# A change to a kernel

A Trainium2 kernel in raw Bass. Each change is traced through the code before it is run; then its result is given, and at the end why.

## The inputs

From the reference program:

~~~python
D_MODEL = 1024
BATCH = 1
SEQ = 256
DEPTH = 1
D_MIX = D_MODEL
D_A = D_MIX // 2
D_B = D_MIX - D_A
A_GROUPS = 8
A_GROUP_DIM = D_A // A_GROUPS
CHUNK = 128
B_HEADS = 8
HEAD_DIM = D_B // B_HEADS
DILATED_BRANCHES = ((128, 1), (512, 4), (2048, 16))
ROPE_THETA = 10000.0
D_IN = 2 * D_A + 3 * D_B
N_KEYS = 128
N_EXPERTS = N_KEYS * N_KEYS
PEER_HEADS = 8
PEER_TOPK = 16
D_KEY = 256
PEER_TOKEN_BLOCK = 128
EPS = 1e-6
DEPTH_2 = 2
CHUNK_2 = 64
QBLOCK = 128
HEAD_DIM_2 = 64
HEADS_A = 8
HEADS_B = 8
WIDTH_A = HEADS_A * HEAD_DIM_2
WIDTH_B = HEADS_B * HEAD_DIM_2
D_MIX_2 = WIDTH_A + WIDTH_B
IDX_HEADS = 8
IDX_DIM = 64
TOPK_MAX = 256
N_BUCKETS = 32
MAX_DISTANCE = 128
ALPHA = (2.0 * DEPTH_2) ** 0.25
DN_BETA = (8.0 * DEPTH_2) ** -0.25
LN_EPS = 1e-5
SPLIT_SIZES = (WIDTH_A, WIDTH_A, WIDTH_A, WIDTH_A,
               WIDTH_B, WIDTH_B, WIDTH_B, WIDTH_B,
               IDX_HEADS * IDX_DIM, IDX_DIM, IDX_HEADS)
N_IN = int(sum(SPLIT_SIZES))
def setup_inputs(seed=0):
    out = dict(first_inputs(seed))
    for name, value in second_inputs(seed + 1).items():
        if name != "x":
            out[name + "_2"] = value
    return out
def setup_inputs(seed=0):
    import zlib
    import numpy as np
    out = dict(_drawn_inputs(seed))
    spreads = {}
    factors = {'ln_v_g': 3.63,
     'ln_v_b': 3.498,
     'b_spatial': 3.227,
     'out_norm_a_g': 3.397,
     'out_norm_b_g': 3.49,
     'norm2_g': 3.085,
     'final_norm_g': 2.819,
     'rel_bias_2': 6.848}
    for name, (base, spread) in spreads.items():
        noise = np.random.default_rng([zlib.crc32(name.encode()), seed]).standard_normal(out[name].shape)
        drawn = base * np.exp(spread * noise) if base else spread * noise
        out[name] = __import__('jax').numpy.asarray(drawn.astype(out[name].dtype))
    for name, factor in factors.items():
        out[name] = (out[name] * factor).astype(out[name].dtype)
    return out
~~~

## The kernel

This version passes the check below. Parts that the changes do not touch are left out, as marked.

~~~python
import math
from contextlib import ExitStack
import numpy as np
import concourse.bass as bass
from concourse import mybir
F32 = mybir.dt.float32
F32R = mybir.dt.float32r
F16 = mybir.dt.float16
U32 = mybir.dt.uint32
ALU = mybir.AluOpType
ACT = mybir.ActivationFunctionType
AX = mybir.AxisListType
P = 128
T = 256
NB = T // P
D = 1024
KC = D // P
HD = 64
NH = 8
NK = 128
TOPK = 16
LAYERS = 2
EPS = 1e-6
LN_EPS = 1e-5
SCALE = HD ** -0.5
ALPHA = (2.0 * LAYERS) ** 0.25
BIG = 1e30
GONE = 3e38
SLOTS = 3
UNIT = 1024
TD = 224
TS = T - TD
HP_END = 2 * TD + TS
U_AHEAD = 74
BEFORE_PICKS = 45
PICKS_MOVED = 55
STAGE = 15
QUADS = TD // 4
AMID = NK - U_AHEAD
FIRST_AMID = 1
DOWN_TURNS = 20
GATE_PARTS = 2
GATE_SCALE = 2.0 ** 14
CLOCK_TURNS = (18, 8)
HOTS_BY_VECTOR = 2
IDX_TOPK = 64
N_PICK = IDX_TOPK // 8
BUCKETS = 32
SPAN = 2 * T
TABLE = NH * SPAN
def constants():
# ... lines 52 to 63 left out
    parts["iota"] = np.tile(np.arange(P), (P, 1))
# ... lines 65 to 80 left out
    where, at = {}, 0
# ... lines 82 to 85 left out
EARLY = 2 * NB * HD + NB * T + SPAN
U_IN = 0
U_OUT = U_IN + 20
U_QUERY = U_OUT + 8
U_PEER1 = U_QUERY + 16
U_AMID = U_PEER1 + U_AHEAD
U_DOWN = U_PEER1 + NK
U_LAYER = U_DOWN + NK
UNITS_PER_LAYER = 9 * 4 + 1 + 8
U_KI = [U_LAYER + layer * UNITS_PER_LAYER + 4 for layer in range(LAYERS)]
TURN_AT = 6 * DOWN_TURNS + 2
FOLD_AT = TURN_AT + 2
PARTS = 3
FIRST_CHUNKS = [4, 5, 6, 7, 0, 1, 2, 3]
FIRST_COLUMN = [7, 6, 0, 2, 3, 4, 1, 5]
GATE_BANKS, UP_BANKS = (2, 0), (3, 1)
GROUPS = P // TS
GATHERS = NK // GROUPS
GATHER_SLOTS = 3
FIRST_ADDED = 6
G_OUT, G_QUERY, G_LAYER, G_PER_LAYER = 5, 7, 11, 12
FIRST_GROUPS = ["q", "k", "v", "v_a", "u_a"]
FIRST_COLUMNS = (2, 3, 4, 1, 0)
def first_plan():
    before = {3: [("relative", 0)], 10: [("turned", 0)], 11: [("scores", 0)], 13: [("scores", 1), ("exps", 0)],
              15: [("probs", 0), ("exps", 1)], 16: [("values", 0), ("moments_v", 0)],
              17: [("probs", 1), ("root_v", 0), ("center_v", 0)], 18: [("values", 1), ("scale_v", 0)]}
    steps = []
    for n in range(4 * len(FIRST_GROUPS)):
        steps += before.get(n, []) + [("unit", n)]
        if n % 4 == 3:
            steps.append(("out", n // 4))
    return steps
OUT_ORDER = [(0, 2), (0, 3), (1, 2), (1, 3), (0, 0), (0, 1), (1, 0), (1, 1)]
OUT_WHOLE = len(OUT_ORDER) - SLOTS
LAYER_OUT = [(0, 0), (0, 1), (1, 0), (0, 2), (0, 3), (1, 1), (1, 2), (1, 3)]
LAYER_WHOLE = len(LAYER_OUT) - SLOTS
LAST_UNIT = 36
LAYER_GROUPS = ["qI", "kI", "qA", "kA", "qB", "kB", "vB", "vA", "gA", "gB"]
def layer_plan():
    before = {6: [("turn_w", 0)], 7: [("index", 0), ("top", 0)], 9: [("index", 1)], 10: [("bias", 0)],
              14: [("stick_z", 0)], 15: [("stick_z", 1)], 16: [("top", 1), ("stick_exp", 0)], 17: [("stick_exp", 1)],
              18: [("stick_ln", 0)], 19: [("stick_ln", 1)],
              20: [("stick_sp", 0), ("stick_sp", 1)], 21: [("tail", 0)], 22: [("tail", 1)],
              23: [("tail_exp", 0), ("scores", 0)], 24: [("tail_exp", 1)], 25: [("exps", 0)],
              27: [("probs", 0), ("bias", 1)], 28: [("values", 0)], 29: [("scores", 1)],
# ... lines 132 to 134 left out
        for part in range(1 if name == "kI" else 4):
# ... lines 136 to 139 left out
def amid_after(quad):
    if quad == QUADS - 1:
        return AMID - 1
    j = quad - FIRST_AMID
    return j if 0 <= j < AMID - 1 else None
def finished_before(quad):
    return min(max(0, quad - FIRST_AMID - 1), AMID - 1)
def gated_before(j):
    return TD if j == AMID - 1 else 4 * min(FIRST_AMID + j + 2, QUADS)
def added_after(col):
    when = [FIRST_ADDED + 18 * k // 5 for k in range(GATHERS)]
    return when.index(col) if col in when else None
def units_through(g):
    if g < G_OUT:
        return U_IN + 4 * (g + 1)
    if g < G_QUERY:
        return U_OUT + 4 * (g - G_OUT + 1)
    if g < G_LAYER:
        return U_QUERY + 4 * (g - G_QUERY + 1)
    layer, j = divmod(g - G_LAYER, G_PER_LAYER)
    return U_LAYER + layer * UNITS_PER_LAYER + (4 if j == 0 else 4 * j + 1)
def seat(h):
    return (h % 2) * (NH // 2) + h // 2
def program(nc, x, consts, cols, rows, wsT, bsT, skT, w_in, w_out, w_query, exp_u, exp_v, w2, w2_ki, w2_wi, w_out2,
            lng2, rel_bias, scratch, skewed, x_kept, out):
    where, _ = constants()
    with ExitStack() as ctx:
        sb = lambda name, shape, dt=F32: ctx.enter_context(nc.sbuf_tensor(name, shape, dt))
        psum = lambda name, shape: ctx.enter_context(nc.psum_tensor(name, shape, F32))
        sem = lambda name: ctx.enter_context(nc.semaphore(name))
        def home(first):
            n = (first - (nc.sbuf_base + 31) // 32 * 32) % 512
            if n:
                sb(f"gap{nc.sbuf_base}", [P, n // 4])
        flat = sb("H", [P, NK * T])
        H = flat[:, 0:NK * TD].rearrange("p (a t) -> p a t", t=TD)
# ... lines 176 to 178 left out
        def const(name):
            first, n = where[name]
            return cst_early[:, first:first + n] if first < EARLY else cst[:, first - EARLY:first - EARLY + n]
        ident, iota, suffix, ones = const("ident"), const("iota"), const("suffix"), const("ones")
# ... lines 183 to 186 left out
        X = sb("X", [P, NB, D])
        home(192)
        XTh = sb("XTh", [P, KC, T], F32R)
        XTl = sb("XTl", [P, KC, T], F32R)
        gain = sb("gain", [P, 4, KC])
        RB = sb("RB", [P, T])
        GF = sb("GF", [KC, P])
# ... lines 194 to 197 left out
        ringh = sb("ringh", [P, SLOTS, UNIT], F32R)
        ringl = sb("ringl", [P, SLOTS, UNIT], F32R)
        stat = sb("stat", [P, NB, 16])
        bn = sb("bn", [P, NB, 2, 6])
        nmax = sb("nmax", [P, NB, NH])
        lsum = sb("lsum", [P, NB, NH])
        rsum = sb("rsum", [P, NB, NH])
        PICKT = sb("PICKT", [P, 3, T])
        gs = sb("gs", [P, NB, 2, NH])
        home(192)
        HP = sb("HP", [P, PARTS, 512], F32R)
        WI = sb("WI", [P, NB, NH])
        zeros = sb("zeros", [P, P])
        primer = sb("primer", [P, 1])
        m8 = sb("m8", [P, 8])
        GP = sb("GP", [P, GATE_PARTS, T], F16)
        ln_eps = sb("ln_eps", [P, 1])
        at = [0]
        def place(n):
            v = flat[:, at[0]:at[0] + n]
            at[0] += n
            assert at[0] <= NK * T
            return v
        XN = place(2048).rearrange("p (b d) -> p b d", b=NB)
        SM = place(2048).rearrange("p (h s) -> p h s", h=NH)
        PT = place(2048).rearrange("p (h k t) -> p h k t", h=NH, k=NB)
        MIX = place(2048).rearrange("p (b d) -> p b d", b=NB)
        shared_end = at[0]
        keysT = place(2 * NK).rearrange("p (a k) -> p a k", a=2)
        UA = place(1024).rearrange("p (b d) -> p b d", b=NB)
        VA = place(1024).rearrange("p (b d) -> p b d", b=NB)
        ATT = place(1024).rearrange("p (b d) -> p b d", b=NB)
        VV = place(1024).rearrange("p (b d) -> p b d", b=NB)
        QK = place(2048).rearrange("p (b d) -> p b d", b=NB)
        QKT = place(2048).rearrange("p (c t) -> p c t", c=KC)
        WST = place(1024).rearrange("p (g q) -> p g q", g=NH)
        LV = place(1024)
        LVG, LVB = LV[:, 0:512], LV[:, 512:1024]
        ROT = place(1024).rearrange("p (n d) -> p n d", n=2)
# ... lines 237 to 241 left out
        FIRST_HOT = halves[:, 0:2 * 4 * P].rearrange("p (s n e) -> p s n e", s=2, n=4)
        GATED_HOT = halves[:, 2 * 4 * P:2 * 4 * P * (1 + GATE_PARTS)].rearrange("p (s n a e) -> p s n a e", s=2, n=4, a=GATE_PARTS)
        at[0] = 60 * TD
        QT = place(4096).rearrange("p (n t) -> p n t", n=2 * NH)
        SS = place(4096).rearrange("p (b n k) -> p b n k", b=NB, n=2 * NH)
        WK = place(4096).rearrange("p (b n k) -> p b n k", b=NB, n=2 * NH)
        CAND = WK.rearrange("p b n k -> p (b n k)").rearrange("p (b h k) -> p b h k", b=NB, h=NH)
        V16 = place(512).rearrange("p (b n k) -> p b n k", b=NB, n=2 * NH)
        IX = place(512).bitcast(U32).rearrange("p (b n k) -> p b n k", b=NB, n=2 * NH)
        IXF = place(512).rearrange("p (b n k) -> p b n k", b=NB, n=2 * NH)
        SC = place(256).rearrange("p (b h k) -> p b h k", b=NB, h=NH)
        CI = place(256).bitcast(U32).rearrange("p (b h k) -> p b h k", b=NB, h=NH)
        CH = IX.rearrange("p b (a h) k -> p a b h k", a=2)
        PICK = place(768).rearrange("p (a b n) -> p a b n", a=3, b=NB)
        CWK = QT.rearrange("p n t -> p (n t)").rearrange("p (b h k) -> p b h k", b=NB, h=NH)
        assert at[0] <= NK * TD
        at[0] = NK * TD
        GATHERED = [place(D) for _ in range(GATHER_SLOTS)]
        ACC = place(D)
        TAIL = ACC[:, 0:2 * STAGE * TS].rearrange("p (s c t) -> p s c t", s=2, c=STAGE)
        EF, E = GATHERED[1][:, 0:P], GATHERED[2].bitcast(U32)[:, 0:2 * P].rearrange("p (a n) -> p a n", a=2)
        IDX = RB[:, 0:64].bitcast(U32).rearrange("p (a n) -> p a n", a=2)
        ZD, GQ, GA, SEL = (RB[:, 32 * n:32 * n + 32] for n in range(2, 6))
        tail_h = nc.dram_tensor("tail_h", (P, NK * TS), F32, kind="Internal").ap()
        at[0] = shared_end
        FT = [place(1024).rearrange("p (c t) -> p c t", c=4) for _ in range(5)]
        QIT, QAT, KAT, QBT, KBT = FT
        KW, KD = place(256), PICKT[:, 2, :]
        TM = [place(1024).rearrange("p (b d) -> p b d", b=NB) for _ in range(4)]
        VAT, GAT, VBT, GBT = TM
        GATE_A, GATE_B = (g.rearrange("p b d -> p (b d)").rearrange("p (c t) -> p c t", c=4) for g in (GAT, GBT))
        MIXT = MIX.rearrange("p b d -> p (b d)").rearrange("p (c t) -> p c t", c=KC)
        Z = place(3072).rearrange("p (h q) -> p h q", h=NH)
        SP_ = place(3072).rearrange("p (h q) -> p h q", h=NH)
        EA = place(3072).rearrange("p (h q) -> p h q", h=NH)
        BT = place(3072).rearrange("p (h c) -> p h c", h=NH)
        BM = XN.rearrange("p b d -> p (b d)").rearrange("p (h s) -> p h s", h=NH)
        SCO = place(768).rearrange("p (n s) -> p n s", n=3)
        MASK = PICKT[:, 0:NB, :]
        FG = SM.rearrange("p h s -> p (h s)")[:, 0:D]
        LNW = place(2048)
        LNG, LNB = LNW[:, 0:D], LNW[:, D:2 * D]
        XTF = XN.rearrange("p b d -> p (b d)").rearrange("p (c t) -> p c t", c=KC)
        W4 = psum("W4", [P, 4, 512])
        A4 = psum("A4", [P, 4, 512])
        IOTA, TG = A4[:, 0, 0:P], A4[:, 2:4, 0:T]
        CF = W4[:, 3, :].rearrange("p (a b h k) -> p a b h k", a=2, b=NB, h=NH)
        EQ = A4[:, :, :].rearrange("p b n -> p (b n)").rearrange("p (h k j) -> p h k j", h=NH, k=TOPK)
        SECOND = A4[:, 0, 0:P].rearrange("p (h k) -> p h k", h=NH)
        W8 = W4[:, :, :].rearrange("p b (c t) -> p (b c) t", c=2)
        A8 = A4[:, :, :].rearrange("p b (c t) -> p (b c) t", c=2)
        DOWN = [W4[:, 0, :], W4[:, 1, :], W4[:, 2, :], W4[:, 3, :], A4[:, 2, :], A4[:, 3, :], A4[:, 0, :], A4[:, 1, :]]
# ... lines 294 to 304 left out
        tr_done, tr_act, tr_dve = sem("tr_done"), sem("tr_act"), sem("tr_dve")
# ... lines 306 to 316 left out
        h_final, xt_kept, v_done, v_back, end_gain = (sem(n) for n in ("h_final", "xt_kept", "v_done", "v_back", "end_gain"))
# ... lines 318 to 335 left out
        hi_done, lo_done, tr_lo = sem("hi_done"), sem("lo_done"), sem("tr_lo")
# ... lines 337 to 340 left out
        hh_done, hl_done = sem("hh_done"), sem("hl_done")
# ... lines 342 to 346 left out
            def load(src):
                u = unit[0]
                if u >= SLOTS:
                    sp.wait_ge(lo_done, u - SLOTS + 1)
                sp.dma_start(ring[:, u % SLOTS, :], src).then_inc(slot_in[u % SLOTS], 16)
                unit[0] += 1
# ... lines 353 to 403 left out
            def split_low(u):
                slot = u % SLOTS
                pool.wait_ge(hi_done, u + 1)
                pool.tensor_tensor(ringl[:, slot, :], ring[:, slot, :], ringh[:, slot, :].bitcast(F32), ALU.subtract)\
                    .then_inc(lo_done, 1)
# ... lines 409 to 436 left out
            def gather_rows(g):
                pool.indirect_dma_start(GATHERED[g % GATHER_SLOTS], None, exp_v.rearrange("a b d -> (a b) d"),
                                        bass.IndirectOffsetOnAxis(IDX[:, 0, g:g + 1], axis=0))\
                    .then_inc(gath_in[g % GATHER_SLOTS], 16)
            def gather_kept(g):
                pool.indirect_dma_start(ZD[:, g:g + 1], None, bass.AP(tail_h.tensor, 0, [[1, P * NK * TS], [1, 1]]),
                                        bass.IndirectOffsetOnAxis(IDX[:, 1, g:g + 1], axis=0))\
                    .then_inc(zd_in[g % GATHER_SLOTS], 16)
# ... lines 445 to 471 left out
        def _(pe):
            unit = [0]
            grp = [0]
            def used(ins):
                ins.then_inc(unit_used, 1)
                unit[0] += 1
            def product(dst, stationary, moving, start, stop):
                passes = ((0, 0), (0, 1), (1, 0))
                for n, (a, b) in enumerate(passes):
                    last = pe.matmul(dst, stationary[a], moving[b], start=start and n == 0, stop=stop and n == 2,
                                     skip_group_check=True)
                return last
            def begin_group():
                g = grp[0]
                if g >= 2:
                    pe.wait_ge(grp_free[g % 2], 2 * (g // 2))
                return 2 * (g % 2)
            def end_group():
                grp[0] += 1
# ... lines 491 to 505 left out
            def unit_cols(b0, j, first=None, final=None):
                first, final = j == 0 if first is None else first, j == 3 if final is None else final
                u = unit[0]
                wh, wl = (a[:, u % SLOTS, :].rearrange("p (k n) -> p k n", k=2) for a in (ringh, ringl))
                chunks = [(kk, m) for kk in range(2) for m in range(4)]
                pe.wait_ge(hi_done, u + 1)
                for kk, m in chunks:
                    k, f = 2 * j + kk, slice(m * P, (m + 1) * P)
                    pe.matmul(A8[:, 2 * b0 + m, :], wh[:, kk, f], XTh[:, k, :], start=first and kk == 0 and m % 2 == 0, stop=False,
                              skip_group_check=True)
                    pe.matmul(A8[:, 2 * b0 + m, :], wh[:, kk, f], XTl[:, k, :], start=False, stop=False,
                              skip_group_check=True)
                pe.wait_ge(lo_done, u + 1)
                for kk, m in chunks:
                    k, f = 2 * j + kk, slice(m * P, (m + 1) * P)
                    last = pe.matmul(A8[:, 2 * b0 + m, :], wl[:, kk, f], XTh[:, k, :], start=False,
                                     stop=final and kk == 1 and m % 2 == 1, skip_group_check=True)
                used(last)
            def group_rows(n=None):
                b0 = begin_group()
                for j in range(4):
                    if n is not None:
                        split_chunks(n, j)
                    unit_rows(b0, j)
                end_group()
            def group_cols(n=None):
                b0 = begin_group()
                for j in range(4):
                    if n is not None:
                        split_chunks(n, j)
                    unit_cols(b0, j)
                end_group()
            def keep_clock(spare, src, n):
                for c in range(n):
                    pe.transpose(spare, src[:, (c % KC) * P:(c % KC + 1) * P], ident)
            def transpose_pass(src, ready, before, spare=None):
                for tb in range(NB):
                    pe.wait_ge(ready, before + tb + 1)
                    for c in range(KC):
                        last = pe.transpose(W8[:, c, tb * P:(tb + 1) * P], src[:, tb, c * P:(c + 1) * P], ident)
                        if tb == NB - 1 and c % 2:
                            last.then_inc(tr_done, 1)
                    if spare is not None:
                        keep_clock(spare, src[:, 0, :], CLOCK_TURNS[tb])
            def split_chunks(n, j):
                pe.wait_ge(tr_lo, 4 * n + j + 1)
# ... lines 552 to 608 left out
            def turn_half(half, ready, before):
                for tb in range(NB):
                    pe.wait_ge(ready, before + tb + 1)
                    for c in range(4 * half, 4 * half + 4):
                        last = pe.transpose(W8[:, c, tb * P:(tb + 1) * P], MIX[:, tb, c * P:(c + 1) * P], ident)
                        if tb == NB - 1 and c % 2:
                            last.then_inc(tr_done, 1)
# ... lines 616 to 637 left out
            for n, (half, j) in enumerate(OUT_ORDER[:OUT_WHOLE]):
# ... lines 639 to 641 left out
                if n in (0, 2):
                    pe.wait_ge(grp_free[(G_OUT + half) % 2], 2 * ((G_OUT + half) // 2))
                pe.wait_ge(tr_lo, 4 + (j - 2) % 4 + 1)
                for tb in range(NB):
                    last = rows_part(U_OUT + n, 2 * ((G_OUT + half) % 2), j, tb, n in (0, 2), False)
                used(last)
            for tb in range(NB):
                for n, (half, j) in enumerate(OUT_ORDER[OUT_WHOLE:], OUT_WHOLE):
                    pe.wait_ge(tr_lo, 4 + (j - 2) % 4 + 1)
                    last = rows_part(U_OUT + n, 2 * ((G_OUT + half) % 2), j, tb, False, j == 1)
                    if tb == NB - 1:
# ... lines 653 to 669 left out
            def up_part(slot, dst, chunks):
                for k in chunks:
                    f = slice(k * P, (k + 1) * P)
                    last = product(dst, (ringh[:, slot, f], ringl[:, slot, f]), (XTh[:, k, :], XTl[:, k, :]),
                                   k == 0, k == KC - 1)
                return last
            def up(slot, bank):
                up_part(slot, W4[:, bank, 0:T], range(KC)).then_inc(unit_used, 1)
            def down_chunks(slot, part, chunks, first=False, final=False):
                for m in chunks:
                    f = slice(m * P, (m + 1) * P)
                    if first and m == UP_BANKS[(AMID - 1) % 2]:
                        pe.wait_ge(col_done, AMID)
                    pe.matmul(DOWN[m][:, 0:2 * TD], ringh[:, slot, f], HP[:, part, 0:2 * TD], start=first, stop=False,
                              skip_group_check=True)
                    last = pe.matmul(DOWN[m][:, TD:HP_END], ringl[:, slot, f], HP[:, part, TD:HP_END], start=False, stop=final,
                                     skip_group_check=True)
                    if final and m in FIRST_CHUNKS[1:-1:2]:
                        last.then_inc(pair_done, 1)
                return last
            def down(slot, part, first=False):
                down_chunks(slot, part, FIRST_COLUMN if first else range(KC), first).then_inc(unit_used, 1)
            def ahead(i, s):
                pe.wait_ge(lo_done, SLOTS * i + (U_PEER1 + s + 1))
                pe.wait_ge(u_gelu, SLOTS * i + (s + 1))
                up((U_PEER1 + s) % SLOTS, s)
# ... lines 696 to 706 left out
            pe.wait_ge(end_gain, 16)
            pe.transpose(A8[:, 4, 0:KC], GF[:], ident[0:KC, 0:KC]).then_inc(end_turned, 1)
            for col in range(U_AHEAD - SLOTS, U_AHEAD):
                ahead(col // SLOTS, col % SLOTS)
# ... lines 711 to 731 left out
            pe.wait_ge(lo_done, U_DOWN + 1)
            pe.wait_ge(hl_done, 1)
            down(U_DOWN % SLOTS, 0, first=True)
            pe.wait_ge(lo_done, U_DOWN + 2)
            pe.wait_ge(hl_done, 2)
            down((U_DOWN + 1) % SLOTS, 1)
            with pe.Fori(0, DOWN_TURNS) as i:
                for n in range(2, 8):
                    pe.wait_ge(lo_done, 6 * i + (U_DOWN + n + 1))
                    pe.wait_ge(hl_done, 6 * i + (n + 1))
                    down((U_DOWN + n) % SLOTS, n % PARTS)
            for n in range(6 * DOWN_TURNS + 2, NK):
                pe.wait_ge(lo_done, U_DOWN + n + 1)
                pe.wait_ge(hl_done, n + 1)
                slot, part = (U_DOWN + n) % SLOTS, n % PARTS
                if n < NK - 2:
                    down(slot, part)
                elif n == NK - 2:
                    down_chunks(slot, part, FIRST_CHUNKS[0:2])
                    pe.wait_ge(lo_done, U_LAYER)
                    pe.wait_ge(hl_done, NK)
                    down_chunks((U_DOWN + NK - 1) % SLOTS, (NK - 1) % PARTS, FIRST_CHUNKS[0:2], final=True)
                    down_chunks(slot, part, FIRST_CHUNKS[2:]).then_inc(unit_used, 1)
                else:
                    down_chunks(slot, part, FIRST_CHUNKS[2:], final=True).then_inc(unit_used, 1)
                if n == TURN_AT:
                    pe.wait_ge(x_in, 32)
                    for c in range(KC):
                        for tb in range(NB):
                            pe.matmul(DOWN[c][:, TD + tb * P:TD + (tb + 1) * P], X[:, tb, c * P:(c + 1) * P], ident,
                                      start=False, stop=False, skip_group_check=True)
                if n == FOLD_AT:
                    pe.wait_ge(gath_used, GATHERS)
                    for c in range(KC):
                        pe.matmul(DOWN[c][:, 2 * TD:HP_END], ACC[:, c * P:(c + 1) * P], SEL, start=False, stop=False,
                                  skip_group_check=True)
            unit[0] = U_LAYER
            grp[0] = G_LAYER
            for layer in range(LAYERS):
                if layer:
                    for tb in range(NB):
# ... lines 773 to 780 left out
                def product_out(name):
                    g = g0 + LAYER_GROUPS.index(name)
                    pe.wait_ge(grp_free[g % 2], 2 * (g // 2 + 1))
                for step, arg in layer_plan():
                    r = NB * (layer + 1) + (arg if step in ("scores", "probs", "values") else 0)
                    keys = P * (arg + 1) if step in ("index", "scores") else 0
                    if step == "unit":
                        n, j, part = arg
                        if part == 0:
                            b0 = begin_group()
                            if layer == 0 and j < 2:
                                pe.wait_ge(v_done, 4 * (j + 1))
                            if layer == 0 and LAYER_GROUPS[j] == "kI":
                                pe.wait_ge(rb_ready, 1)
                        if j == 0:
                            split_chunks(3 + 2 * layer, part)
                        if LAYER_GROUPS[j] == "kI":
                            u = unit[0]
# ... lines 799 to 807 left out
                                last = pe.matmul(A4[:, b0, 0:T], wl[:, k, :], XTh[:, k, :], start=False, stop=k == KC - 1,
                                                 skip_group_check=True)
                            used(last)
                        elif layer == 0 and j == 0:
                            unit_cols(b0, FIRST_CHUNKS[2 * part] // 2, part == 0, part == 3)
                            if part == 0:
                                pe.wait_ge(v_done, KC)
                                for tb in range(NB):
                                    for c in range(KC):
                                        last = pe.transpose(W4[:, 2 * tb + c // 4, (c % 4) * P:(c % 4 + 1) * P],
                                                            XTF[:, c, tb * P:(tb + 1) * P], ident)
                                    last.then_inc(v_back, 1)
                            if part == 2:
# ... lines 821 to 933 left out
        def _(act):
            steps = [0]
            squares = [0]
            def step(ins):
                ins.then_inc(act_step, 1)
                steps[0] += 1
                act.wait_ge(act_step, steps[0])
            def rms(tb, src, junk, width, slot):
                step(act.activation(junk, src, ACT.Square, accum_out=stat[:, tb, slot:slot + 1]))
                step(act.activation(stat[:, tb, slot + 1:slot + 2], stat[:, tb, slot:slot + 1], ACT.Copy,
                                    scale=1.0 / width, bias=EPS))
                act.activation(stat[:, tb, slot + 2:slot + 3], stat[:, tb, slot + 1:slot + 2], ACT.Sqrt)\
                    .then_inc(sqrt_done, 1)
            split = [0]
            def split_high(end):
                for u in range(split[0], end):
                    act.wait_ge(slot_in[u % SLOTS], 16 * (u // SLOTS + 1))
                    if u >= SLOTS:
                        act.wait_ge(unit_used, u - SLOTS + 1)
                    if u in U_KI:
                        act.wait_ge(late_in, 32)
                        raw = ring[:, u % SLOTS, :].rearrange("p (k n) -> p k n", k=KC)
                        act.activation(raw[:, :, HD:HD + NH], w_idx[:, U_KI.index(u), :, :], ACT.Copy).then_inc(wi_set, 1)
                        act.wait_ge(wi_set, U_KI.index(u) + 1)
                    act.activation(ringh[:, u % SLOTS, :], ring[:, u % SLOTS, :], ACT.Copy).then_inc(hi_done, 1)
                split[0] = end
            def group_done(g):
                split_high(units_through(g) + 2)
                act.wait_ge(unit_used, units_through(g))
            def transposed_high(n, g, chunks=range(KC), seen=0):
                for at, c in enumerate(chunks, seen):
                    act.wait_ge(tr_done, KC // 2 * n + at // 2 + 1)
                    scale = 1.0 if g is None else gain[:, g, c:c + 1]
                    act.activation(XTh[:, c, :], W8[:, c, :], ACT.Copy, scale=scale).then_inc(tr_act, 1)
# ... lines 968 to 1029 left out
            for tb in range(NB):
# ... lines 1031 to 1033 left out
                step(act.activation(XN[:, tb, 0:512], X[:, tb, 0:512], ACT.Square, accum_out=stat[:, tb, 0:1]))
                act.activation(stat[:, tb, 7:8], stat[:, tb, 0:1], ACT.Copy, scale=1.0 / D, bias=EPS).then_inc(half_sq, 1)
                act.wait_ge(grp_free[(G_OUT + 1) % 2], 2 * ((G_OUT + 1) // 2) + tb + 1)
                act.activation(XN[:, tb, 512:1024], X[:, tb, 512:1024], ACT.Square, accum_out=stat[:, tb, 4:5])\
# ... lines 1038 to 1050 left out
            for tb in range(NB):
                act.wait_ge(keys_done, tb + 1)
                act.activation(SS[:, tb, 0:8, :].rearrange("p n k -> p (n k)"),
                               (W4, A4)[tb][:, 0:2, :].rearrange("p a b -> p (a b)"), ACT.Copy).then_inc(keys_act, 1)
            act.nop().then_inc(u_gelu, SLOTS)
            step(act.activation(primer[:, 0:1], zeros[:, 0:1], ACT.Gelu_apprx_tanh))
            def ahead_high(col):
                u = U_PEER1 + col + SLOTS
                act.wait_ge(slot_in[u % SLOTS], 16 * (u // SLOTS + 1))
                act.activation(ringh[:, u % SLOTS, :], ring[:, u % SLOTS, :], ACT.Copy).then_inc(hi_done, 1)
            def tail_gelu(col, src):
                n, c = divmod(col, STAGE)
                if c == 0 and n >= 2:
                    act.wait_ge(tail_out[n % 2], 16 * (n // 2))
                act.activation(TAIL[:, n % 2, c, :], src[:, TD:T], ACT.Gelu_apprx_tanh).then_inc(tail_set, 1)
            def keep_tail(n):
                cols = min(STAGE, NK - n * STAGE)
                act.wait_ge(tail_set, n * STAGE + cols)
                act.dma_start(tail_h[:, n * STAGE * TS:(n * STAGE + cols) * TS],
                              TAIL[:, n % 2, 0:cols, :].rearrange("p c t -> p (c t)")).then_inc(tail_out[n % 2], 16)
            def ahead_gelu(col):
                tail_gelu(col, W4[:, col % SLOTS, :])
                act.activation(H[:, col, :], W4[:, col % SLOTS, 0:TD], ACT.Gelu_apprx_tanh).then_inc(u_gelu, 1)
            def ahead(col):
                act.wait_ge(unit_used, U_PEER1 + col + 1)
                ahead_high(col)
                if col and col % STAGE == 0:
                    keep_tail(col // STAGE - 1)
                ahead_gelu(col)
            act.activation(HP[:, :, 2 * TD:HP_END], zeros[:, 0:TS].unsqueeze(1).broadcast_to([P, PARTS, TS]), ACT.Copy)
            for col in range(BEFORE_PICKS):
                ahead(col)
            for tb in range(NB):
                act.wait_ge(gmax_ready, tb + 1)
                act.activation(PICK[:, 2, tb, :], PICK[:, 2, tb, :], ACT.Exp).then_inc(gexp_done, 1)
            for col in range(BEFORE_PICKS, U_AHEAD - SLOTS):
                ahead(col)
                q = col - PICKS_MOVED
                if 0 <= q < GROUPS:
                    act.wait_ge(idx_set, 1)
                    act.dma_start(IDX[q * TS:(q + 1) * TS, :, :], E[P - TS:P, :, q * GATHERS:(q + 1) * GATHERS]).then_inc(idx_in, 16)
                    act.wait_ge(pick_ready, NB)
                    act.dma_start(GQ[q * TS:(q + 1) * TS, :], PICK[P - TS:P, 2, 1, q * GATHERS:(q + 1) * GATHERS])\
# ... lines 1094 to 1097 left out
            act.wait_ge(end_turned, 1)
            act.activation(gain[:, 3, :], A8[:, 4, 0:KC], ACT.Copy).then_inc(end_kept, 1)
            act.wait_ge(rest_in, 16)
            act.wait_ge(pickT_ready, 1)
            act.activation(IOTA, iota, ACT.Copy).then_inc(iota_set, 1)
            def last_hots(quad):
                for n in range(HOTS_BY_VECTOR, 4):
                    tt = 4 * quad + n
                    act.activation(FIRST_HOT[:, quad % 2, n, :], iota, ACT.Abs, scale=-1.0, bias=PICKT[:, 0, tt:tt + 1])\
                        .then_inc(hot_abs, 1)
                act.wait_ge(hot_abs, (4 - HOTS_BY_VECTOR) * (quad + 1))
                hot = FIRST_HOT[:, quad % 2, HOTS_BY_VECTOR:4, :]
                act.activation(hot, hot, ACT.Relu, scale=-1.0, bias=1.0).then_inc(hot_act, 1)
            def copy_gates(quad):
                c = U_AHEAD + finished_before(quad)
                act.wait_ge(gate_dve, quad + 3)
                act.activation(H[:, c:NK, 4 * quad:4 * quad + 4],
                               W4[:, GATE_BANKS[quad % 2], :].rearrange("p (t e) -> p e t", t=4)[:, c:NK, :],
                               ACT.Copy, scale=1.0 / GATE_SCALE).then_inc(gate_act, 1)
            act.nop().then_inc(gate_act, 2)
            act.wait_ge(x_saved, 16)
            def column_high(col, part):
                act.wait_ge(h_final, col + 1)
                act.activation(HP[:, part, TD:2 * TD], H[:, bass.ds(col, 1), :].rearrange("p a t -> p (a t)"), ACT.Copy)\
                    .then_inc(hh_done, 1)
            def next_high(unit, slot_count, slot):
                act.wait_ge(unit_used, unit)
                act.wait_ge(slot_in[slot], slot_count)
                act.activation(ringh[:, slot, :], ring[:, slot, :], ACT.Copy).then_inc(hi_done, 1)
# ... lines 1127 to 1164 left out
                    column_high(6 * i + (n + PARTS), n % PARTS)
                    next_high(6 * i + (U_DOWN + n + 1), 32 * i + 16 * (u // SLOTS + 1), u % SLOTS)
            step(act.activation(primer[:, 0:1], zeros[:, 0:1], ACT.Sqrt))
            for n in range(6 * DOWN_TURNS, NK - 1):
                u = U_DOWN + n + SLOTS
                act.wait_ge(unit_used, U_DOWN + n + 1)
                if n == TURN_AT:
                    act.wait_ge(hl_done, -(-KC * T // TD))
                    act.activation(XTF[:, :, TD:T], zeros[:, 0:TS].unsqueeze(1).broadcast_to([P, KC, TS]), ACT.Copy)
                if n + PARTS < NK:
                    column_high(n + PARTS, n % PARTS)
                next_high(U_DOWN + n + 1, 16 * (u // SLOTS + 1), u % SLOTS)
            split[0] = U_LAYER + SLOTS - 1
            act.wait_ge(end_kept, 1)
            for p in range(KC // 2 + 1):
                if p < KC // 2 - 1:
                    act.wait_ge(pair_done, p + 1)
                elif p == KC // 2 - 1:
                    act.wait_ge(unit_used, U_LAYER)
                high = range(2) if p == 0 else range(2 * p - 2, 2 * p) if p > 1 else ()
                for c in FIRST_CHUNKS[2 * p:2 * p + 2]:
                    act.activation(XTF[:, c, 0:TD], DOWN[c][:, 0:TD], ACT.Copy).then_inc(xt_kept, 1)
                for at in high:
                    c = FIRST_CHUNKS[at]
                    act.wait_ge(v_done, at + 1)
                    act.activation(XTh[:, c, :], XTF[:, c, :], ACT.Copy, scale=gain[:, 3, c:c + 1]).then_inc(tr_act, 1)
                if p == KC // 2 - 1:
                    split_high(U_LAYER + SLOTS)
            for tb in range(NB):
                act.wait_ge(v_back, tb + 1)
                rms(tb, W4[:, 2 * tb:2 * tb + 2, :].rearrange("p a b -> p (a b)"), MIX[:, tb, :], D, 0)
            for layer in range(LAYERS):
                g0 = G_LAYER + G_PER_LAYER * layer
                if layer:
# ... lines 1199 to 1201 left out
                def mix_high(chunks):
                    for c in chunks:
                        if c < KC // 2:
                            act.wait_ge(stick_out, NB * layer + c // 2 + 1)
                        else:
                            act.wait_ge(mix_ready, NB * (layer + 1))
                        act.activation(XTh[:, c, :], MIXT[:, c, :], ACT.Copy).then_inc(tr_act, 1)
                for step_name, arg in layer_plan():
                    r = NB * (layer + 1) + (arg if step_name in ("exps", "probs") else 0)
                    if step_name == "unit":
                        split_high(U_LAYER + UNITS_PER_LAYER * layer + arg[0] + SLOTS)
                        if arg[0] == LAST_UNIT:
                            act.wait_ge(unit_used, U_LAYER + UNITS_PER_LAYER * layer + LAST_UNIT)
                            mix_high(range(4))
                        if layer == 0 and arg[0] == 2:
                            act.wait_ge(rb_done, 1)
                            act.activation(RB[:, :], A4[:, 0, 0:T], ACT.Copy).then_inc(rb_ready, 1)
                    elif step_name == "out":
                        name, g = LAYER_GROUPS[arg], g0 + arg
                        act.wait_ge(unit_used, units_through(g))
                        if name == "kI":
                            if layer:
                                act.activation(KW, A4[:, 2 * (g % 2), 0:T], ACT.Copy).then_inc(grp_free[g % 2], 1)
                            act.wait_ge(grp_free[g % 2], 2 * (g // 2) + 1)
                            act.dma_start(KD[HD:P, :], KW[0:HD, :]).then_inc(kd_in, 16)
                        elif layer == 0 and name[0] in "qk":
                            pass
                        elif name[0] in "qkg":
                            for b in range(2):
# ... lines 1231 to 1233 left out
                                act.activation(destination[name][:, 2 * b:2 * b + 2, :], A8[:, c, :],
                                               ACT.Silu if name[0] == "g" else ACT.Copy).then_inc(grp_free[g % 2], 1)
                        else:
                            for tb in range(NB):
# ... lines 1238 to 1284 left out
        def _(dve):
            steps = [0]
            roots = [0]
            def step(ins):
                ins.then_inc(dve_step, 1)
                steps[0] += 1
                dve.wait_ge(dve_step, steps[0])
            def inverse_root(tb, slot):
                roots[0] += 1
                dve.wait_ge(sqrt_done, roots[0])
                step(dve.reciprocal(stat[:, tb, slot + 3:slot + 4], stat[:, tb, slot + 2:slot + 3]))
                return stat[:, tb, slot + 3:slot + 4]
            def transposed_low(n, g, chunks=range(KC)):
                for at, c in enumerate(chunks):
                    dve.wait_ge(tr_act, high_seen[0] + 2 * (at // 2) + 2)
                    scale = 1.0 if g is None else gain[:, g, c:c + 1]
                    ins = dve.scalar_tensor_tensor(out=XTl[:, c, :], in0=W8[:, c, :], scalar=scale,
                                                   in1=XTh[:, c, :].bitcast(F32), op0=ALU.mult, op1=ALU.subtract)
                    if c % 2:
                        ins.then_inc(tr_lo, 1)
                high_seen[0] += len(chunks)
# ... lines 1306 to 1496 left out
            def hots(quad):
                first, s = 4 * quad, quad % 2
                for n in range(4):
                    tt = slice(first + n, first + n + 1)
                    dve.scalar_tensor_tensor(out=GATED_HOT[:, s, n, :, :],
                                             in0=IOTA.unsqueeze(1).broadcast_to([P, GATE_PARTS, P]), scalar=PICKT[:, 1, tt],
                                             in1=GP[:, :, tt].broadcast_to([P, GATE_PARTS, P]),
                                             op0=ALU.is_equal, op1=ALU.mult)
                k = HOTS_BY_VECTOR
                dve.tensor_tensor(FIRST_HOT[:, s, 0:k, :], IOTA.unsqueeze(1).broadcast_to([P, k, P]),
                                  PICKT[:, 0, first:first + k].unsqueeze(2).broadcast_to([P, k, P]), ALU.is_equal)\
                    .then_inc(hot_ready, 1)
            def apply_gates(quad):
                c = U_AHEAD + finished_before(quad)
                if c > U_AHEAD:
                    dve.wait_ge(col_done, c - U_AHEAD)
                h = H[:, 0:c, 4 * quad:4 * quad + 4]
                dve.scalar_tensor_tensor(out=h, in0=W4[:, GATE_BANKS[quad % 2], :].rearrange("p (t e) -> p e t", t=4)[:, 0:c, :],
                                         scalar=1.0 / GATE_SCALE, in1=h, op0=ALU.mult, op1=ALU.mult).then_inc(gate_dve, 1)
            def finish_amid(j):
                col, gated = U_AHEAD + j, gated_before(j)
                dve.wait_ge(amid_gelu, j + 1)
                if gated < TD:
                    dve.wait_ge(rest_gelu, j + 1)
                dve.wait_ge(gate_act, 2 + gated // 4)
                dve.tensor_tensor(H[:, col, 0:gated], TG[:, j % 2, 0:gated], H[:, col, 0:gated], ALU.mult)\
                    .then_inc(col_done, 1)
# ... lines 1524 to 1535 left out
            def next_low(unit, slot):
                dve.wait_ge(hi_done, unit)
                dve.tensor_tensor(ringl[:, slot, :], ring[:, slot, :], ringh[:, slot, :].bitcast(F32), ALU.subtract)\
                    .then_inc(lo_done, 1)
            def column_low(col, part):
                dve.wait_ge(hh_done, col + 1)
                dve.tensor_tensor(HP[:, part, 0:TD], H[:, col, :], HP[:, part, TD:2 * TD].bitcast(F32), ALU.subtract)\
                    .then_inc(hl_done, 1)
            def add_gathered(g):
                dve.wait_ge(gath_in[g % GATHER_SLOTS], 16 * (g // GATHER_SLOTS + 1))
# ... lines 1546 to 1553 left out
                if g == 0:
                    dve.tensor_scalar(ACC, rows_in, gate, None, ALU.mult).then_inc(gath_used, 1)
                else:
                    dve.scalar_tensor_tensor(out=ACC, in0=rows_in, scalar=gate, in1=ACC, op0=ALU.mult, op1=ALU.add)\
# ... lines 1558 to 1573 left out
                if added_after(n) is not None:
                    add_gathered(added_after(n))
            dve.wait_ge(end_kept, 1)
            def first_low(chunks):
                for at, c in enumerate(chunks):
                    dve.wait_ge(tr_act, high_seen[0] + at + 1)
                    ins = dve.scalar_tensor_tensor(out=XTl[:, c, :], in0=XTF[:, c, :], scalar=gain[:, 3, c:c + 1],
                                                   in1=XTh[:, c, :].bitcast(F32), op0=ALU.mult, op1=ALU.subtract)
                    if c % 2:
                        ins.then_inc(tr_lo, 1)
                high_seen[0] += len(chunks)
            for p in range(KC // 2 + 1):
                for at in range(2 * p, min(2 * p + 2, KC)):
                    c = FIRST_CHUNKS[at]
                    dve.wait_ge(xt_kept, at + 1)
                    dve.tensor_tensor(XTF[:, c, :], DOWN[c][:, TD:HP_END], XTF[:, c, :], ALU.add).then_inc(v_done, 1)
                if p == 0:
                    first_low(FIRST_CHUNKS[0:2])
                elif p > 1:
                    first_low(FIRST_CHUNKS[2 * p - 2:2 * p])
            next_low(U_LAYER + 2, (U_LAYER + 1) % SLOTS)
            for tb in range(NB):
                r = inverse_root(tb, 0)
                dve.nop().then_inc(r_ready, 1)
            dve.wait_ge(ln_in, 32)
            for tb in range(NB):
# ... lines 1600 to 1603 left out
            for layer in range(LAYERS):
# ... lines 1605 to 1608 left out
                def mix_low(chunks):
                    for at, c in enumerate(chunks):
                        dve.wait_ge(tr_act, high_seen[0] + at + 1)
                        ins = dve.tensor_tensor(XTl[:, c, :], MIXT[:, c, :], XTh[:, c, :].bitcast(F32), ALU.subtract)
                        if c % 2:
                            ins.then_inc(tr_lo, 1)
                    high_seen[0] += len(chunks)
                for step_name, arg in layer_plan():
# ... lines 1617 to 1732 left out
                def add_half(tb, half):
                    g = g0 + 10 + half
                    c = slice(half * 512, (half + 1) * 512)
                    dve.scalar_tensor_tensor(out=X[:, tb, c], in0=X[:, tb, c], scalar=ALPHA,
                                             in1=A4[:, 2 * (g % 2) + tb, :], op0=ALU.mult, op1=ALU.add,
                                             accum_out=stat[:, tb, 8 + half:9 + half]).then_inc(grp_free[g % 2], 1)
                for tb in range(NB):
                    add_half(tb, 0)
                def finish(tb, half):
                    c = slice(half * 512, (half + 1) * 512)
                    dve.scalar_tensor_tensor(out=X[:, tb, c], in0=XN[:, tb, c], scalar=stat[:, tb, 6:7], in1=LNB[:, c],
                                             op0=ALU.mult, op1=ALU.add).then_inc(layer_x, 1)
# ... lines 1745 to 1764 left out
def _groups(w, n):
    return w.reshape(4, 2, P, n, 512).transpose(3, 0, 2, 1, 4).reshape(n, 4, P, UNIT)
def kernel(**inputs):
# ... lines 1768 to 1799 left out
    for name, v in host.items():
        arrays[name] = _np.ascontiguousarray(v)
        args[name] = nc.dram_tensor(name, v.shape, _mybir.dt.from_np(v.dtype), kind="ExternalInput").ap()
    scratch = nc.dram_tensor("scratch", (NH, SPAN), _mybir.dt.float32, kind="Internal").ap()
    skewed = nc.dram_tensor("skewed", (P, TABLE + 1), _mybir.dt.float32, kind="Internal").ap()
    x_kept = nc.dram_tensor("x_kept", (T, D), _mybir.dt.float32, kind="Internal").ap()
    out = nc.dram_tensor("out", (1, T, D), _mybir.dt.float32, kind="ExternalOutput").ap()
# ... lines 1807 to 1810 left out
~~~

## The check

Each version is built for the chip and then run in the instruction-level simulator with its race detector on. The run must end, and the outputs must be finite and agree with the reference within bounds. A version can fail by a data race, a semaphore race, a deadlock, NaN or inf, wrong values, a read of memory that it has not written, or a refusal by the build. The simulator fills memory that was never written with NaN and refuses most reads of bytes that still belong to an earlier tile. The race detector takes semaphore waits and drains, with what follows from them, as order. Queue order serves between TensorE's matmuls and transposes, except in the row-tile case below; on another engine it does not order a compute instruction's write after an earlier compute instruction's read, whatever the distance. It also counts as data races, when nothing orders them, two engines on one PSUM bank and 32-partition quadrant, reads included; two matmuls from different row tiles of one tiling mode into one bank and quadrant; and two Pool instructions in which different Q7 cores both read or both write the same 16 partitions, the cores being counted from each operand's start partition. A wait on an engine's compute instruction covers its earlier compute instructions. Most reads of SBUF or PSUM bytes last written under another tensor's name are refused, padding included.

## Change 1, to the kernel above

~~~diff
--- before.py
+++ after.py
@@ -30,7 +30,6 @@
 UNIT = 1024
 TD = 224
 TS = T - TD
-HP_END = 2 * TD + TS
 U_AHEAD = 74
 BEFORE_PICKS = 45
 PICKS_MOVED = 55
@@ -205,7 +204,7 @@
         PICKT = sb("PICKT", [P, 3, T])
         gs = sb("gs", [P, NB, 2, NH])
         home(192)
-        HP = sb("HP", [P, PARTS, 512], F32R)
+        HP = sb("HP", [P, PARTS, 2 * TD], F32R)
         WI = sb("WI", [P, NB, NH])
         zeros = sb("zeros", [P, P])
         primer = sb("primer", [P, 1])
@@ -680,10 +679,8 @@
                     f = slice(m * P, (m + 1) * P)
                     if first and m == UP_BANKS[(AMID - 1) % 2]:
                         pe.wait_ge(col_done, AMID)
-                    pe.matmul(DOWN[m][:, 0:2 * TD], ringh[:, slot, f], HP[:, part, 0:2 * TD], start=first, stop=False,
-                              skip_group_check=True)
-                    last = pe.matmul(DOWN[m][:, TD:HP_END], ringl[:, slot, f], HP[:, part, TD:HP_END], start=False, stop=final,
-                                     skip_group_check=True)
+                    last = product(DOWN[m][:, 0:TD], (ringh[:, slot, f], ringl[:, slot, f]),
+                                   (HP[:, part, TD:2 * TD], HP[:, part, 0:TD]), first, final)
                     if final and m in FIRST_CHUNKS[1:-1:2]:
                         last.then_inc(pair_done, 1)
                 return last
@@ -758,12 +755,12 @@
                     pe.wait_ge(x_in, 32)
                     for c in range(KC):
                         for tb in range(NB):
-                            pe.matmul(DOWN[c][:, TD + tb * P:TD + (tb + 1) * P], X[:, tb, c * P:(c + 1) * P], ident,
+                            pe.matmul(DOWN[c][:, tb * P:(tb + 1) * P], X[:, tb, c * P:(c + 1) * P], ident,
                                       start=False, stop=False, skip_group_check=True)
                 if n == FOLD_AT:
                     pe.wait_ge(gath_used, GATHERS)
                     for c in range(KC):
-                        pe.matmul(DOWN[c][:, 2 * TD:HP_END], ACC[:, c * P:(c + 1) * P], SEL, start=False, stop=False,
+                        pe.matmul(DOWN[c][:, TD:T], ACC[:, c * P:(c + 1) * P], SEL, start=False, stop=False,
                                   skip_group_check=True)
             unit[0] = U_LAYER
             grp[0] = G_LAYER
@@ -789,7 +786,8 @@
                         if part == 0:
                             b0 = begin_group()
                             if layer == 0 and j < 2:
-                                pe.wait_ge(v_done, 4 * (j + 1))
+                                pe.wait_ge(v_done, j + 1)
+                                pe.wait_ge(xt_kept, j + 1)
                             if layer == 0 and LAYER_GROUPS[j] == "kI":
                                 pe.wait_ge(rb_ready, 1)
                         if j == 0:
@@ -811,7 +809,9 @@
                         elif layer == 0 and j == 0:
                             unit_cols(b0, FIRST_CHUNKS[2 * part] // 2, part == 0, part == 3)
                             if part == 0:
-                                pe.wait_ge(v_done, KC)
+                                split_chunks(3, 3)
+                                pe.wait_ge(v_done, KC // 2)
+                                pe.wait_ge(xt_kept, KC // 2)
                                 for tb in range(NB):
                                     for c in range(KC):
                                         last = pe.transpose(W4[:, 2 * tb + c // 4, (c % 4) * P:(c % 4 + 1) * P],
@@ -1077,7 +1077,6 @@
                 if col and col % STAGE == 0:
                     keep_tail(col // STAGE - 1)
                 ahead_gelu(col)
-            act.activation(HP[:, :, 2 * TD:HP_END], zeros[:, 0:TS].unsqueeze(1).broadcast_to([P, PARTS, TS]), ACT.Copy)
             for col in range(BEFORE_PICKS):
                 ahead(col)
             for tb in range(NB):
@@ -1168,28 +1167,26 @@
             for n in range(6 * DOWN_TURNS, NK - 1):
                 u = U_DOWN + n + SLOTS
                 act.wait_ge(unit_used, U_DOWN + n + 1)
-                if n == TURN_AT:
-                    act.wait_ge(hl_done, -(-KC * T // TD))
-                    act.activation(XTF[:, :, TD:T], zeros[:, 0:TS].unsqueeze(1).broadcast_to([P, KC, TS]), ACT.Copy)
                 if n + PARTS < NK:
                     column_high(n + PARTS, n % PARTS)
                 next_high(U_DOWN + n + 1, 16 * (u // SLOTS + 1), u % SLOTS)
             split[0] = U_LAYER + SLOTS - 1
             act.wait_ge(end_kept, 1)
-            for p in range(KC // 2 + 1):
+            def keep_odd(p):
+                c = FIRST_CHUNKS[2 * p + 1]
+                act.wait_ge(tr_lo, 4 * 3 + p + 1)
+                act.activation(XTF[:, c, :], DOWN[c][:, 0:T], ACT.Copy).then_inc(xt_kept, 1)
+            for p in range(KC // 2):
                 if p < KC // 2 - 1:
                     act.wait_ge(pair_done, p + 1)
-                elif p == KC // 2 - 1:
+                else:
                     act.wait_ge(unit_used, U_LAYER)
-                high = range(2) if p == 0 else range(2 * p - 2, 2 * p) if p > 1 else ()
                 for c in FIRST_CHUNKS[2 * p:2 * p + 2]:
-                    act.activation(XTF[:, c, 0:TD], DOWN[c][:, 0:TD], ACT.Copy).then_inc(xt_kept, 1)
-                for at in high:
-                    c = FIRST_CHUNKS[at]
-                    act.wait_ge(v_done, at + 1)
-                    act.activation(XTh[:, c, :], XTF[:, c, :], ACT.Copy, scale=gain[:, 3, c:c + 1]).then_inc(tr_act, 1)
-                if p == KC // 2 - 1:
-                    split_high(U_LAYER + SLOTS)
+                    act.activation(XTh[:, c, :], DOWN[c][:, 0:T], ACT.Copy, scale=gain[:, 3, c:c + 1]).then_inc(tr_act, 1)
+                if p:
+                    keep_odd(p - 1)
+            keep_odd(KC // 2 - 1)
+            split_high(U_LAYER + SLOTS)
             for tb in range(NB):
                 act.wait_ge(v_back, tb + 1)
                 rms(tb, W4[:, 2 * tb:2 * tb + 2, :].rearrange("p a b -> p (a b)"), MIX[:, tb, :], D, 0)
@@ -1577,20 +1574,15 @@
             def first_low(chunks):
                 for at, c in enumerate(chunks):
                     dve.wait_ge(tr_act, high_seen[0] + at + 1)
-                    ins = dve.scalar_tensor_tensor(out=XTl[:, c, :], in0=XTF[:, c, :], scalar=gain[:, 3, c:c + 1],
+                    ins = dve.scalar_tensor_tensor(out=XTl[:, c, :], in0=DOWN[c][:, 0:T], scalar=gain[:, 3, c:c + 1],
                                                    in1=XTh[:, c, :].bitcast(F32), op0=ALU.mult, op1=ALU.subtract)
                     if c % 2:
                         ins.then_inc(tr_lo, 1)
                 high_seen[0] += len(chunks)
-            for p in range(KC // 2 + 1):
-                for at in range(2 * p, min(2 * p + 2, KC)):
-                    c = FIRST_CHUNKS[at]
-                    dve.wait_ge(xt_kept, at + 1)
-                    dve.tensor_tensor(XTF[:, c, :], DOWN[c][:, TD:HP_END], XTF[:, c, :], ALU.add).then_inc(v_done, 1)
-                if p == 0:
-                    first_low(FIRST_CHUNKS[0:2])
-                elif p > 1:
-                    first_low(FIRST_CHUNKS[2 * p - 2:2 * p])
+            for p in range(KC // 2):
+                first_low(FIRST_CHUNKS[2 * p:2 * p + 2])
+                c = FIRST_CHUNKS[2 * p]
+                dve.tensor_copy(XTF[:, c, :], DOWN[c][:, 0:T]).then_inc(v_done, 1)
             next_low(U_LAYER + 2, (U_LAYER + 1) % SLOTS)
             for tb in range(NB):
                 r = inverse_root(tb, 0)
~~~

### Trace

1. The hunks in order.
- `HP_END` (480) is removed.
- `HP` shrinks to [P, 3, 448].
- `down_chunks` now calls `product` into `DOWN[m][:, 0:224]`: three matmuls, `start=first` on the first.
- The TURN_AT matmuls move to `DOWN[c][:, 0:128]` and `[:, 128:256]`.
- The FOLD_AT matmuls move to `DOWN[c][:, 224:256]`.
- Layer 0, j<2: PE waits `v_done >= j+1`, `xt_kept >= j+1`.
- Layer 0, j=0, part 0: PE waits `tr_lo >= 16`, `v_done >= 4`, `xt_kept >= 4` before the transposes into W4.
- The ACT zeroing of `HP[:, :, 448:480]` is removed.
- The ACT zeroing of `XTF[:, :, 224:256]` and its `hl_done` wait are removed. ACT writes XTh straight from DOWN; `keep_odd` copies odd chunks to XTF; `split_high` moves to the end.
- DVE reads DOWN for XTl and copies even chunks to XTF.

2. The product's operands. Passes are (ringh, HP high), (ringh, HP low), (ringl, HP high). `column_high` writes `HP[:, part, TD:2*TD]`, `column_low` writes `[0:TD]`, so index 0 is high and 1 is low. The HP slices are F32R with 224 columns, inside the 448 columns that remain, and the output `DOWN[m][:, 0:224]` is inside one bank. No printed line still names `HP_END`. `hl_done` covers both halves, as `column_low` waits on `hh_done`.

3. Columns 224:256 of each DOWN bank. No down matmul writes them now. The Trainium skill's page "PSUM — Partial Sum Buffer" states that a first matmul clears the written-bits of the whole bank for the quadrants written, and a later non-first matmul overwrites where the bit is clear. Column 0 issues `start=True` once per bank, on 128 partitions. At n = TURN_AT = 122 the tb=1 matmul covers 128:256: it adds on 128:224 and overwrites on 224:256, per element. At n = 124 the fold adds the tail onto 224:256. Column t then holds the sum plus x for token t, which is what XTF received before. Tokens 224:256 get x plus fold, as before with the zeroed XTF.

4. Bank map. DOWN[0..3] = W4 banks 0..3; DOWN[4], [5] = A4 banks 2, 3; DOWN[6], [7] = A4 banks 0, 1. Pairs by p: (4,5), (6,7), (0,1), (2,3). `FIRST_CHUNKS[1:-1:2]` = [5, 7, 1], so `pair_done` 1..3 follow the last matmul of each pair; pair 3 uses `unit_used >= U_LAYER`.

5. Can ACT and DVE meet on one bank? For even chunk 4: ACT writes XTh[4] from A4 bank 2 (`tr_act` +1); DVE waits for that count, reads the bank for XTl[4], later copies it. ACT never reads an even chunk again. For odd chunk 5: ACT reads bank 3 (`tr_act` +2), DVE waits +2, reads it, raises `tr_lo`; `keep_odd(0)` waits `tr_lo >= 13`. Is 13 that increment? `split_chunks(3, part)` waits `4*3 + part + 1` for these same pairs in the passing code, so the base is 12. Values 13, 14, 15, 16 match chunks 5, 7, 1, 3. `tr_act` order stays FIRST_CHUNKS order, eight increments. ACT and DVE are serialized on every bank.

6. Deadlock test. ACT order: high 4,5; high 6,7; keep 5; high 0,1; keep 7; wait `unit_used`, high 2,3; keep 1; keep 3; `split_high(U_LAYER+3)`. DVE depends only on `tr_act`. U_LAYER = 300. `split[0]` = 302, so units 300 and 301 are already split. Unit 302 needs `unit_used >= 300`, already met. Unit 300 needs `lo_done >= 301`; `next_low(U_LAYER + 2, ...)` is for unit 301, and the lines for unit 300 (1558 to 1573) are left out and unchanged. `xt_kept >= 4` needs only `tr_lo >= 16`. No cycle.

7. Writes to XTF after the removed `hl_done` wait. XTF is `flat[:, 0:2048]`, H columns 0..9. ACT's `keep_odd` follows a wait on `pair_done`, raised by PE after `hl_done >= NK`, which covers DVE's reads of H; those waited on `hh_done`, covering ACT's. DVE's copies follow `tr_act`, which follows `pair_done`. All 256 columns of all eight chunks are written, so no zeroing is needed.

8. PE overwrites of DOWN banks in layer 0. G_LAYER = 11, so j=0 has g=11, b0 = 2. `unit_cols` writes `A8[:, 4+m]`, A4 banks 2, 3, which are chunks 4, 5. `v_done >= 1` is DVE's copy of chunk 4, after both lows; `xt_kept >= 1` is ACT's copy of chunk 5, after both highs. Both readers are finished. j=1 has g=12, b0 = 0, banks A4 0, 1, chunks 6, 7, with counts 2 and 2. This matches.

9. Transposes into W4. `v_done >= 4` covers DVE through the copy of chunk 2, including the low of chunk 3; `xt_kept >= 4` covers all ACT reads. All XTF writes are therefore complete, and W4 banks 0..3 are free.

10. Other waiters on `v_done`. The final count falls from 8 to 4, `xt_kept` likewise. The printed waiters are all updated. Lines 821 to 933 (`if part == 2:`) and 1600 to 1603 are left out; whether they wait on these semaphores cannot be seen. `rb_done` work on A4 bank 0 at part 2 follows the count-4 waits in PE order.

11. XTh written by ACT earlier than before. Earlier readers are the query and up matmuls and DVE's earlier lows. ACT waits on `pair_done`, a later PE instruction, which covers the matmuls. The DVE reads preceded `tr_lo`, which PE waited on. Unit part 0 reads XTh/XTl chunks 4, 5 after `tr_lo >= 13`; parts 1..3 read (6,7), (0,1), (2,3) after 14..16.

12. PE still writing while pair 0 is read. After `pair_done` 1, PE writes chunks 6, 7, 0, 1, 2, 3, all other banks. TURN and FOLD (n = 122, 124) precede n = 126 in PE order. DVE's copy and its two lows read only; DVE's scalar_tensor_tensor has one PSUM input, with a pointer scalar and an SBUF input at partition 0. `tensor_copy` fp32 PSUM to SBUF is legal.

13. Values. XTh = round(gain·DOWN), XTl = gain·DOWN − XTh, from the same fp32 data. The low product now accumulates in the same PSUM element in fp32, an equal three-pass sum. `SEL` gives 32 columns, matching 224:256. `home(192)` precedes HP, so its address is unchanged; later tensors move down by 768 bytes and are named by handle. One residue: the removed HP zeroing followed the `primer` step and carried no semaphore.

14. Weighing. No fault is found in the printed lines. The riskiest new access is `keep_odd`'s second ACT read of an odd bank while DVE works on DOWN, closed by `act.wait_ge(tr_lo, 4 * 3 + p + 1)`; next is the TURN_AT write spanning set and clear bits, resolved by the bank-wide clear of column 0. Residual risk lies in unseen waits on `v_done`. The forecast is a pass.

Verdict before the run: it passes the check (chance of passing: 82 in 100).

### Result

The version passed the check. It also gave the right result on a Trainium2 chip.

## Why change 1 passed

A near version failed with a data race:

~~~text
PsumBankConflict: PSUM bank conflict (core 0): DVE READ(A4) and the earlier Activation READ(A4) both use PSUM bank 7, partitions 0-31, and nothing orders them: the earlier instruction is Activation instruction #1081 and engine DVE is only synchronized with Activation instructions through #1080.
Prior Instruction I-8986 : ACT Activation out=[dt.float32@H_set+1280:[[32768, 128], [1, 256]]] in=[dt.float32@A4_set+1536:[[2048, 128], [1, 256]], 0, 1, 0] func=ActivationFunctionType.Copy  update:S[xt_kept]++1
[cut]
~~~

From that version to this one:

~~~diff
--- before.py
+++ after.py
@@ -1173,4 +1173,8 @@
             split[0] = U_LAYER + SLOTS - 1
             act.wait_ge(end_kept, 1)
+            def keep_odd(p):
+                c = FIRST_CHUNKS[2 * p + 1]
+                act.wait_ge(tr_lo, 4 * 3 + p + 1)
+                act.activation(XTF[:, c, :], DOWN[c][:, 0:T], ACT.Copy).then_inc(xt_kept, 1)
             for p in range(KC // 2):
                 if p < KC // 2 - 1:
@@ -1180,6 +1184,7 @@
                 for c in FIRST_CHUNKS[2 * p:2 * p + 2]:
                     act.activation(XTh[:, c, :], DOWN[c][:, 0:T], ACT.Copy, scale=gain[:, 3, c:c + 1]).then_inc(tr_act, 1)
-                c = FIRST_CHUNKS[2 * p + 1]
-                act.activation(XTF[:, c, :], DOWN[c][:, 0:T], ACT.Copy).then_inc(xt_kept, 1)
+                if p:
+                    keep_odd(p - 1)
+            keep_odd(KC // 2 - 1)
             split_high(U_LAYER + SLOTS)
             for tb in range(NB):
~~~

The riskiest place is the odd chunks of `DOWN`. Each such PSUM bank is read twice by ACT (into XTh, then into XTF) and once by DVE in `first_low`. The rule comes from the Trainium skill's page "PSUM — Partial Sum Buffer": two engines on one bank and quadrant collide, and reads against reads count. The line that keeps it right is `act.wait_ge(tr_lo, 4 * 3 + p + 1)` in `keep_odd`. DVE raises `tr_lo` on its low of the odd chunk, so ACT's second read follows DVE's read.

The near version issued the XTF copy directly after the two XTh activations, with no wait. The message names that copy: `update:S[xt_kept]++1`, source `A4_set+1536`. That is A4 bank 3 (3 × 512), which is `DOWN[5]`, the odd chunk of pair 0; destination `H_set+1280` is 5 × 256, `XTF[:, 5, :]`. DVE had waited on `tr_act` only through #1080, and the copy was #1081. The DVE instruction is cut from the message; the only printed DVE read of `DOWN[5]` at this point is the low of chunk 5 in `first_low`, which waits on `tr_act` for XTh of chunk 5, the activation directly before the copy.

In the kernel before the change, each bank had one ACT read, and `dve.wait_ge(xt_kept, at + 1)` ordered DVE behind it. The near version on a chip: not run.

The trace in hindsight. The forecast was right. Step 5 decided it: it tied `tr_lo` values 13 to 16 to chunks 5, 7, 1, 3 and closed ACT's second read of each odd bank, the access that the near version left unordered. Steps 3, 8 and 9 closed the written-bits on columns 224:256 and the PE overwrites. Steps 6 and 10 rested on left-out lines (the low split of unit 300, other waiters on `v_done` and `xt_kept`); the run ended, so neither hides a deadlock. The correct chip result supports step 3's reading of the bank-wide clear.

To carry over. When a change gives ACT a second read of a PSUM bank that DVE also reads, check that waits or drains order the two reads, for instance that this read waits on the semaphore raised by DVE's read of that bank or by a later DVE compute instruction, or that DVE's read waits on the semaphore raised by this second read or by a later ACT compute instruction. A DVE wait on the first ACT read does not cover the later one, and two reads on one bank and quadrant still conflict.
